# A change to a kernel

A Trainium2 kernel in raw Bass. Each change is traced through the code before it is run; then its result is given, and at the end why.

## The inputs

From the reference program:

~~~python
D_MODEL = 1024
BATCH = 1
SEQ = 256
DEPTH = 2
GRID_W = 64
N_Q_HEADS = 8
N_KV_HEADS = 2
HEAD_DIM = 64
Q_BLOCK = 128
ROPE_THETA = 10000.0
ATTN_WIDTH = N_Q_HEADS * HEAD_DIM
KV_WIDTH = N_KV_HEADS * HEAD_DIM
SGU_GROUPS = 8
SGU_WIDTH = 512
SGU_GROUP_DIM = SGU_WIDTH // SGU_GROUPS
SGU_CHUNK = 128
Q_END = ATTN_WIDTH
K_END = Q_END + KV_WIDTH
V_END = K_END + KV_WIDTH
Z_END = V_END + 2 * SGU_WIDTH
GA_END = Z_END + D_MODEL
IN_COLS = GA_END + D_MODEL
N_EXPERTS = 64
TOP_K = 8
N_GROUPS = 8
TOPK_GROUPS = 4
EXPERT_FF = 256
SHARED_FF = 256
ROUTED_SCALE = 2.5
MOE_BLOCK = 128
ALPHA = (2 * DEPTH) ** 0.25
BETA = (8 * DEPTH) ** -0.25
D_A = D_MODEL // 2
HEAD_A = 64
N_HEADS_A = D_A // HEAD_A
LORA_DECAY = 64
LORA_ICLR = 64
LORA_GATE = 128
N_DIR = 2
C_RWKV = 3 * D_A + N_DIR * LORA_DECAY + N_DIR * LORA_ICLR + LORA_GATE
RWKV_SPLITS = [D_A, 2 * D_A, 3 * D_A, 3 * D_A + N_DIR * LORA_DECAY,
               3 * D_A + N_DIR * LORA_DECAY + N_DIR * LORA_ICLR]
def setup_inputs(seed=0):
    out = dict(first_inputs(seed))
    for name, value in second_inputs(seed + 1).items():
        if name != "x":
            out[name + "_2"] = value
    return out
def setup_inputs(seed=0):
    import zlib
    import numpy as np
    out = dict(_drawn_inputs(seed))
    spreads = {}
    factors = {'q_scale': 8.0,
     'k_scale': 8.0,
     'sgu_ln_g': 7.632,
     'sgu_ln_b': 8.0,
     'b_spatial': 8.0,
     'norm_ffn1_2': 3.84,
     'k_k_2': 27.564,
     'ln_x_g_2': 24.168,
     'ln_x_b_2': 20.463,
     'q_gain_2': 5.321,
     'k_gain_2': 5.486,
     'subln_g_2': 14.353,
     'norm_ffn2_2': 5.274}
    for name, (base, spread) in spreads.items():
        noise = np.random.default_rng([zlib.crc32(name.encode()), seed]).standard_normal(out[name].shape)
        drawn = base * np.exp(spread * noise) if base else spread * noise
        out[name] = __import__('jax').numpy.asarray(drawn.astype(out[name].dtype))
    for name, factor in factors.items():
        out[name] = (out[name] * factor).astype(out[name].dtype)
    return out
~~~

## The kernel

This version passes the check below. Parts that the changes do not touch are left out, as marked.

~~~python
import math
from contextlib import ExitStack
import numpy as np
import concourse.bass as bass
from concourse import mybir
from concourse.alu_op_type import AluOpType as ALU
ACT = mybir.ActivationFunctionType
F32 = mybir.dt.float32
F32R = mybir.dt.float32r
AX = mybir.AxisListType.X
P = 128
D = 1024
S = 256
DT = D // P
MT = S // P
DEPTH = 2
BANK = 512
HD = 64
QH, KVH = 8, 2
QW, KVW = QH * HD, KVH * HD
QKW = QW + KVW
SGU = 512
SG = 8
SGD = SGU // SG
TOKC = QW + 2 * KVW + 2 * SGU
IN1 = TOKC + 2 * D
E, TOPK, NG, PG, KEEP_G = 64, 8, 8, 8, 4
OCT = 8
FF = 256
ROUTED_SCALE = 2.5
ALPHA = (2 * DEPTH) ** 0.25
ADA = 6 * D
MODS = ADA // P
ROWS = MODS + SG + DT
RW = 512
RT = RW // P
LORA = 64
CRW = 3 * RW + 4 * LORA + P
CT = CRW // P
CAT = 3 * RW
IN2 = CRW + CAT + 2 * D
DFF = 2816
STEPS = DFF // FF
CH = 64
NCH = S // CH
DECAY = 0.6065306597126334
BH = 4
CAP = 64
STATIC = E // 2
SPILL = S * TOPK // (CAP + 1)
SPILL_COLS = 32
PAIRS = STATIC + SPILL_COLS // 2
TURN_COLS = E + SPILL_COLS
A_SLOTS, A_W = 4, 4096
B_SLOTS, B_W = 4, 2048
NEG = -3.0e38
TAKEN = -3.3e38
def spread(ap, axis, n):
    a = ap.unsqueeze(axis)
    shape = list(a.shape)
    shape[axis] = n
    return a.broadcast_to(shape)
class Banks:
    def __init__(self, tensors, filled, freed):
        self.t, self.filled, self.freed = tensors, filled, freed
        self.count = [0] * len(tensors)
        self.claims = [0] * len(tensors)
        self.uses = {}
    def take(self, key, bank):
        assert key not in self.uses, key
        self.uses[key] = (bank, self.count[bank])
        self.count[bank] += 1
    def claim(self, pe, key):
        b, n = self.uses[key]
        assert self.claims[b] == n, key
        self.claims[b] += 1
        if n:
            pe.wait_ge(self.freed[b], n)
        return self.t[b]
    def fill(self, ins, key):
        ins.then_inc(self.filled[self.uses[key][0]], 1)
    def read(self, eng, key):
        b, n = self.uses[key]
        eng.wait_ge(self.filled[b], n + 1)
        return self.t[b]
    def free(self, ins, key):
        ins.then_inc(self.freed[self.uses[key][0]], 1)
    def evacuated(self, eng, key):
        b, n = self.uses[key]
        eng.wait_ge(self.freed[b], n + 1)
class Chain:
    def __init__(self, eng, sem):
        self.eng, self.sem, self.n = eng, sem, 0
    def mark(self, ins):
        self.n += 1
        ins.then_inc(self.sem, 1)
    def __call__(self, ins):
        self.mark(ins)
        self.eng.wait_ge(self.sem, self.n)
        return ins
class Splits:
    def __init__(self, nc, ctx, prefix):
        self.nc, self.ctx, self.prefix, self.twins = nc, ctx, prefix, {}
    def buffer(self, name, shape):
        at = self.nc.sbuf_base
        plain = self.ctx.enter_context(self.nc.sbuf_tensor(self.prefix + name, shape, F32))
        self.twin(plain[:], name, at)
        return plain
    def part(self, name, arena, at, lo, n):
        view = arena[:, lo:lo + n]
        self.twin(view, name, at + 4 * lo)
        return view
    def twin(self, view, name, at):
        assert at % 32 == 0
        n = 1
        for w in view.shape[1:]:
            n *= w
        twin = self.nc.alloc_sbuf_tensor_at(f"{self.prefix}{name}_parts", [P, n], F32R, offset=at)
        self.twins.setdefault(view.name, []).append((view.offset, n, twin))
    def __call__(self, ap):
        for lo, n, twin in self.twins[ap.name]:
            if lo <= ap.offset < lo + n:
                return bass.AP(twin, ap.offset - lo, [(n, P)] + list(ap.ap)[1:])
        raise KeyError(ap.name)
    def value(self, ap):
        return self(ap).bitcast(F32)
def first_block(nc, a, x_tok, consts):
    with ExitStack() as ctx:
        def sb(name, shape):
            return ctx.enter_context(nc.sbuf_tensor("f_" + name, shape, F32))
        parts_of = Splits(nc, ctx, "f_")
        def sem(name):
            return ctx.enter_context(nc.semaphore("f_" + name))
# ... lines 134 to 137 left out
        ARENA = 16384
        arena_at = nc.sbuf_base
        arena = sb("arena", [P, ARENA])
        chosen = ctx.enter_context(nc.sbuf_tensor("f_chosen", [P, SPILL_COLS], mybir.dt.int32))
# ... lines 142 to 159 left out
        def part(n):
            at[0] += n
            assert at[0] <= ARENA, at
            return arena[:, at[0] - n:at[0]]
# ... lines 164 to 194 left out
        pwT = arena[0:E, 10240:10240 + 2 * S]
        spill = arena[0:E, 11264:11264 + 4 + 3 * SPILL_COLS]
        iota_cap, iota_spill = consts["moe"][:, 0:CAP], consts["moe"][0:E, 64:96]
        earlier_e, row_of_e = consts["moe"][0:E, 96:160], consts["moe"][0:E, 160:161].broadcast_to([E, P])
# ... lines 199 to 203 left out
        sgu_ln = silu_g
        s_go = sem("layer_cleared")
        names = ["a_slot0", "a_slot1", "a_slot2", "a_slot3", "b_slot0", "b_slot1", "b_slot2",
                 "b_slot3", "early_summed", "late_summed", "early_used", "late_used", "pool_steps", "cond_ready", "mod_ready",
                 "rotated", "vln_ready", "gated_ready", "max_ready", "prob_ready", "merged", "var_ready",
                 "std_ready", "x_ready", "weights_ready", "dve_steps", "rows_landed", "x_high_ready", "x_low_ready",
                 "mask_ready", "places_ready", "spilled", "columns_ready", "chosen_ready", "shared_hidden", "shared_done", "sel_ready",
                 "silu_ready", "h_ready", "y_high_ready", "routed_done", "arrived"]
        names += [f"bank_filled{i}" for i in range(8)] + [f"bank_freed{i}" for i in range(8)]
        each = {n: sem(n) for n in names}
        nums = [s.num for s in each.values()]
        cleared = range(min(nums), max(nums) + 1)
        assert len(cleared) == len(nums) and s_go.num not in cleared
        params_landed, ln1_landed, ln2_landed = sem("params_landed"), sem("ln1_landed"), sem("ln2_landed")
        a_landed = [each[f"a_slot{i}"] for i in range(A_SLOTS)]
        b_landed = [each[f"b_slot{i}"] for i in range(B_SLOTS)]
        early_summed, late_summed = each["early_summed"], each["late_summed"]
        early_used, late_used = each["early_used"], each["late_used"]
        pool_steps = each["pool_steps"]
        mod_ready, rotated = each["mod_ready"], each["rotated"]
        vln_ready, gated_ready, max_ready = each["vln_ready"], each["gated_ready"], each["max_ready"]
        prob_ready, merged, var_ready = each["prob_ready"], each["merged"], each["var_ready"]
        std_ready, x_ready, weights_ready = each["std_ready"], each["x_ready"], each["weights_ready"]
        dve_steps, x_high_ready, x_low_ready = each["dve_steps"], each["x_high_ready"], each["x_low_ready"]
        mask_ready, places_ready, spilled = each["mask_ready"], each["places_ready"], each["spilled"]
        columns_ready, chosen_ready = each["columns_ready"], each["chosen_ready"]
        shared_hidden, shared_done, sel_ready = each["shared_hidden"], each["shared_done"], each["sel_ready"]
        silu_ready, h_ready = each["silu_ready"], each["h_ready"]
        y_high_ready, routed_done = each["y_high_ready"], each["routed_done"]
        spill_a, spill_b = [[sem(f"spill_{r}{j}") for j in range(2)] for r in "ab"]
        n_spilled = SPILL_COLS // 2
        arrived, cond_ready = each["arrived"], each["cond_ready"]
        rows_landed = each["rows_landed"]
        filled = [each[f"bank_filled{i}"] for i in range(8)]
        freed = [each[f"bank_freed{i}"] for i in range(8)]
        banks = Banks([ctx.enter_context(nc.psum_tensor(f"f_bank{i}", [P, BANK], F32)) for i in range(8)],
                      filled, freed)
        for b in range(4):
            banks.take(("xT", b), b)
        banks.take("cols", 5)
        banks.take("ada", 4)
        gemm = [("q", 0), ("q", 1), ("kv", 0), ("kv", 1), ("u", 0), ("u", 1), ("v", 0), ("v", 1)]
        for n, key in enumerate(gemm):
            banks.take(key, n % 4)
        banks.take("rest ada", 1)
        for g in range(4):
            banks.take(("gates", g), (0, 2, 3, 0)[g])
        for g in range(2):
            banks.take(("wsT", g), 4 + g)
        for g in range(3):
            banks.take(("qkT", g), (6, 7, 4)[g])
        for m in range(MT):
            banks.take(("sv", m), 2 + m)
        for h in range(QH + 1):
            if 1 <= h <= 4:
# ... lines 259 to 279 left out
        for g in range(2):
            banks.take(("gate2", g), g)
        banks.take(("g", "shared"), 4)
        banks.take("places", 6)
        banks.take(("u", "shared"), 5)
        banks.take("turned", 7)
        banks.take("before", 6)
        banks.take("spill", 7)
        for n in range(4):
            banks.take(("y", n), n)
        for b in range(2):
            for half in range(2):
                banks.take(("pick", b, half), 5)
        for b in range(PAIRS):
            banks.take(("up", b), 4)
            banks.take(("selT", b), 5)
            if b + 2 < PAIRS:
                banks.take(("pick", b + 2, 0), 5)
            banks.take(("hidT", b), 5)
            if b + 2 < PAIRS:
                banks.take(("pick", b + 2, 1), 5)
            for n in range(2):
                banks.take(("down", b, n), 6 + n)
        def spills(b):
            return b % 3 == 2
        def statics(slots, first, n):
            return sum(1 for t in range(n % slots, n + 1, slots) if t < first or not spills((t - first) // 2))
        def spill_pairs(b):
            return sum(1 for c in range(b) if spills(c))
        def columns(b):
            return E + 2 * spill_pairs(b) if spills(b) else 2 * (b - spill_pairs(b))
        n_ada, n_in = ADA // 512, 8
        third = n_ada // 3
        stream = [("ada", c) for c in range(third)]
        stream += [("in", 0), ("ada", 8), ("in", 1), ("in", 2), ("ada", 9), ("in", 3), ("in", 4), ("ada", 4),
                   ("in", 5), ("ada", 5), ("ada", 10), ("in", 6), ("ada", 6), ("in", 7), ("ada", 7), ("ada", 11)]
        assert len(stream) == n_ada + n_in and third == 4
        a_ada = [stream.index(("ada", c)) for c in range(n_ada)]
        a_in = [stream.index(("in", c)) for c in range(n_in)]
        a_wa = len(stream)
        a_wb, a_out, a_shared = a_wa + 1, a_wa + 2, a_wa + 4
        a_exp = a_shared + 1
        last_use = {a_in[c]: (name, 1) for c, name in enumerate(("q", "kv", "u", "v"))}
        last_use |= {a_in[4 + c]: ("gates", 2 * c + 1) for c in range(4)}
        last_use |= {a_wa: ("branch", DT - 1), a_wb: ("branch", DT - 1), a_out: ("out", 0, 1),
                     a_out + 1: ("out", 1, 1), a_shared: ("u", "shared")}
        def slotA(n):
            return ringA[:, n % A_SLOTS, :]
        def slotB(n):
            return ringB[:, n % B_SLOTS, :]
        def rows8(ap):
            return ap.rearrange("p (k c) -> p k c", k=DT)
        def sums_free(eng, c):
            if c >= 2 * third:
                if c >= 2 * third + 2:
                    eng.wait_ge(late_used, c - 2 - 2 * third + 1)
            elif c - 2 == third - 1:
                banks.read(eng, "ada")
            elif c >= 2:
                eng.wait_ge(early_used, c - 1 if c - 2 < third else c - 2)
        block = ctx.enter_context(nc.Block())
        def leave(eng, l):
            eng.nop().then_inc(arrived, 1)
            eng.wait_ge(s_go, l + 1)
        def on_all(src):
            return src.unsqueeze(0).broadcast_to([P] + list(src.shape))
        @block.sync
        def _(sp):
            with sp.Fori(0, DEPTH) as l:
                def slot_free(n):
                    old = n - A_SLOTS
                    if old in last_use:
                        banks.read(sp, last_use[old])
                    elif old >= 0:
                        c = stream[old][1]
                        sp.wait_ge(late_summed if c >= 2 * third else early_summed, c % (2 * third) + 1)
                def load(n, dst, src):
                    slot_free(n)
                    half = dst.shape[1] // 2
                    for h in range(2):
                        sp.dma_start(dst[:, h * half:(h + 1) * half], src[:, h * half:(h + 1) * half]
                                     ).then_inc(a_landed[n % A_SLOTS], 16)
                def load_ada(n, c):
                    load(n, rows8(slotA(n)),
                         a["w_ada"][l, :, c * 512:(c + 1) * 512].rearrange("(k p) c -> p k c", p=P))
                def row(dst, src):
                    sp.dma_start(dst, src).then_inc(rows_landed, 16)
# ... lines 367 to 370 left out
                for n, (kind, c) in enumerate(stream):
                    if kind == "ada":
                        load_ada(n, c)
                    else:
                        w = edges[c + 1] - edges[c]
                        load(n, rows8(slotA(n))[:, :, 0:w],
                             a["w_in"][l, :, edges[c]:edges[c + 1]].rearrange("(k p) c -> p k c", p=P))
                for n, name in ((a_wa, "w_branch_a"), (a_wb, "w_branch_b")):
                    load(n, slotA(n).rearrange("p (k c) -> p k c", k=4),
                         a[name][l].rearrange("(k p) c -> p k c", p=P))
                for c in range(2):
                    load(a_out + c, rows8(slotA(a_out + c)),
                         a["w_out"][l, :, c * 512:(c + 1) * 512].rearrange("(k p) c -> p k c", p=P))
                def gate_up_down(nA, nB, srcs):
                    gu = slotA(nA).rearrange("p (h k c) -> p h k c", h=2, k=DT)
                    for half in range(2):
                        sp.dma_start(gu[:, half], srcs[half].rearrange("(k p) c -> p k c", p=P)
                                     ).then_inc(a_landed[nA % A_SLOTS], 16)
                    yield
                    sp.dma_start(slotB(nB).rearrange("p (k c) -> p k c", k=2),
                                 srcs[2].rearrange("(k p) c -> p k c", p=P)
                                 ).then_inc(b_landed[nB % B_SLOTS], 16)
                    yield
# ... lines 394 to 396 left out
                def gate_up(turn, e):
                    if turn < A_SLOTS:
                        slot_free(a_exp + turn)
                    else:
                        banks.read(sp, ("up", (turn - A_SLOTS) // 2))
                    for half, name in enumerate(("w_gate", "w_up")):
                        sp.dma_start(slotA(a_exp + turn)[:, half * 2048:(half + 1) * 2048],
                                     a[name][l, e].rearrange("(p k) c -> p (k c)", p=P)
                                     ).then_inc(a_landed[(a_exp + turn) % A_SLOTS], 16)
                def down_rows(turn, e):
                    if turn == B_SLOTS - 1:
                        sp.wait_ge(shared_done, 1)
                    elif turn >= B_SLOTS:
                        banks.read(sp, ("down", (turn - B_SLOTS) // 2, 1))
                    sp.dma_start(slotB(1 + turn), a["w_down"][l, e].rearrange("(p k) c -> p (k c)", p=P)
                                 ).then_inc(b_landed[(1 + turn) % B_SLOTS], 16)
                for turn in (0, 1, 2):
# ... lines 414 to 416 left out
                for b in range(2, PAIRS + 1):
                    if b < PAIRS and not spills(b):
                        for j in range(2):
                            gate_up(2 * b + j, columns(b) + j)
                    if b - 1 >= 1 and not spills(b - 1):
                        for j in range(2):
                            if 2 * (b - 1) + j != 2:
                                down_rows(2 * (b - 1) + j, columns(b - 1) + j)
                sp.wait_ge(arrived, 4)
                sp.sem_clear(cleared)
                sp.nop().then_inc(s_go, 1)
        @block.gpsimd
        def _(pool):
            with pool.Fori(0, DEPTH) as l:
                def param(dst, src):
                    pool.dma_start(dst, src).then_inc(params_landed, 16)
# ... lines 433 to 441 left out
                for c in range(2 * third, n_ada):
                    n = a_ada[c]
                    pool.wait_ge(a_landed[n % A_SLOTS], 32 * (n // A_SLOTS + 1))
                    sums_free(pool, c)
                    w, out, engine = rows8(slotA(n)), late_sums[:, c % 2, :], nc.gpsimd
                    step(engine.tensor_scalar(out, w[:, 0, :], cond[:, 0:1], None, ALU.mult))
                    for k in range(1, DT):
                        part_ = late_part[:, k % 2, :]
                        step(engine.tensor_scalar(part_, w[:, k, :], cond[:, k:k + 1], None, ALU.mult))
                        last = engine.tensor_tensor(out, out, part_, ALU.add)
                        if k < DT - 1:
                            step(last)
                    last.then_inc(late_summed, 1)
                banks.read(pool, "rest ada")
                for half, name in enumerate(("ln1_g", "ln1_b")):
                    pool.dma_start(lnp[:, half, :], on_all(a[name][l])).then_inc(ln1_landed, 16)
                pool.wait_ge(x_ready, 1)
                for half, name in enumerate(("ln2_g", "ln2_b")):
                    pool.dma_start(lnp[:, half, :], on_all(a[name][l])).then_inc(ln2_landed, 16)
                def fetch(dst, name, turn, landed):
                    i = turn - E
                    pool.indirect_dma_start(
                        out=dst, out_offset=None, in_=a[name].rearrange("l e (p k) c -> (l e p) (k c)", p=P),
                        in_offset=bass.IndirectOffsetOnAxis(ap=chosen[:, i:i + 1], axis=0),
                        bounds_check=DEPTH * E * P - 1, oob_is_err=False).then_inc(landed, 16)
                pool.wait_ge(chosen_ready, 1)
                for b in filter(spills, range(PAIRS)):
                    banks.read(pool, ("up", b - 2))
                    for j in range(2):
                        n = a_exp + 2 * b + j
                        for half, name in enumerate(("w_gate", "w_up")):
                            fetch(slotA(n)[:, half * 2048:(half + 1) * 2048], name, columns(b) + j, spill_a[j])
                    banks.read(pool, ("down", b - 2, 1))
                    for j in range(2):
                        n = 1 + 2 * b + j
                        fetch(slotB(n), "w_down", columns(b) + j, spill_b[j])
                leave(pool, l)
        n_params = 16 * 7
        @block.tensor
        def _(pe):
            mm = nc.tensor.matmul
            turn = nc.tensor.transpose
            def landed(n):
                pe.wait_ge(a_landed[n % A_SLOTS], 32 * (n // A_SLOTS + 1))
            def to_features(name, src, n_banks):
                for b in range(n_banks):
                    ps = banks.claim(pe, (name, b))
                    for t in range(2):
                        for m in range(MT):
                            o = t * S + m * P
                            last = turn(ps[:, o:o + P], src[:, m, (2 * b + t) * P:(2 * b + t + 1) * P],
                                        ident[:, :])
                    banks.fill(last, (name, b))
            def gate_rows(name, first):
                for g in range(2):
                    ps = banks.claim(pe, (name, g))
                    for t in range(4):
                        j = first + 4 * g + t
                        last = mm(ps[:, t * P:(t + 1) * P], mod[:, j:j + 1].broadcast_to([P, P]),
                                  ident[:, :], start=True, stop=True)
                    banks.fill(last, (name, g))
            def hidden(ps, w):
                for t in range(2):
                    for k in range(DT):
                        last = mm(ps[:, t * S:(t + 1) * S], w[:, k, t * P:(t + 1) * P], hT[:, k, :],
                                  start=(k == 0), stop=(k == DT - 1))
                return last
            def pick(b, half):
                ps = banks.claim(pe, ("pick", b, half))
                if half == 0:
                    pe.wait_ge(sel_ready, b + 1)
                for q in range(4):
                    k = 4 * half + q
                    for m in range(MT):
                        for x, part in enumerate((x_high, x_low)):
                            last = mm(ps[:, q * P:(q + 1) * P], parts_of(part[:, m, k, :]),
                                      parts_of(sel[:, b % 4, m, :]), start=(m == 0 and x == 0),
                                      stop=(m == MT - 1 and x == 1))
                banks.fill(last, ("pick", b, half))
            def up(b):
                ps = banks.claim(pe, ("up", b))
                for half in range(2):
                    banks.evacuated(pe, ("pick", b, half))
                gu = []
                for j in range(2):
                    n = a_exp + 2 * b + j
                    if spills(b):
                        pe.wait_ge(spill_a[j], l * (32 * n_spilled) + 32 * (spill_pairs(b) + 1))
                    else:
                        pe.wait_ge(a_landed[n % A_SLOTS], 32 * statics(A_SLOTS, a_exp, n))
                    gu.append(slotA(n).rearrange("p (h k c) -> p h k c", h=2, k=DT))
                for k in range(DT):
                    for j in range(2):
                        last = mm(ps[j * CAP:(j + 1) * CAP, :].rearrange("p (h c) -> p h c", h=2),
                                  picked[:, b % 2, k, j * CAP:(j + 1) * CAP], gu[j][:, :, k, :],
                                  start=(k == 0), stop=(k == DT - 1))
                banks.fill(last, ("up", b))
            def down(b):
                banks.evacuated(pe, ("hidT", b))
                wd = []
                for j in range(2):
                    n = 1 + 2 * b + j
                    if spills(b):
                        pe.wait_ge(spill_b[j], l * (16 * n_spilled) + 16 * (spill_pairs(b) + 1))
                    else:
                        pe.wait_ge(b_landed[n % B_SLOTS], 16 * statics(B_SLOTS, 1, n))
                    wd.append(slotB(n).rearrange("p (k c) -> p k c", k=2))
                for n in range(2):
                    ps = banks.claim(pe, ("down", b, n))
                    for k in range(2):
                        for j in range(2):
                            last = mm(ps[j * CAP:(j + 1) * CAP, :], hidT[:, k, j * CAP:(j + 1) * CAP],
                                      wd[j][:, k, n * 512:(n + 1) * 512], start=(k == 0), stop=(k == 1))
                    banks.fill(last, ("down", b, n))
            def turn_selection(b):
                ps = banks.claim(pe, ("selT", b))
                for m in range(MT):
                    turn(ps[:, m * P:(m + 1) * P], parts_of.value(sel[:, b % 4, m, :]), ident[:, :])
                c = columns(b)
                for m in range(MT):
                    last = mm(ps[:, S:S + 2], parts_of.value(sel[:, b % 4, m, :]), weight_of[:, m, c:c + 2],
                              start=(m == 0), stop=(m == MT - 1))
                banks.fill(last, ("selT", b))
            def turn_hidden(b):
                ps = banks.claim(pe, ("hidT", b))
                pe.wait_ge(h_ready, b + 1)
                for k in range(2):
                    last = turn(ps[:, k * P:(k + 1) * P], h_tok[:, k, :], ident[:, :])
                banks.fill(last, ("hidT", b))
            def add_to_tokens(b, n, m):
                if m == 0:
                    banks.evacuated(pe, ("down", b, n))
                    if n == 0:
                        banks.evacuated(pe, ("selT", b))
                for part in (y_high, y_low):
                    last = mm(banks.t[2 * m + n][:, :], parts_of(selT[:, b % 2, m * P:(m + 1) * P]),
                              parts_of(part[:, n, :]), start=False, stop=False, skip_group_check=True)
                return last
            pe.wait_ge(consts["landed"], consts["count"])
            pe.wait_ge(consts["x_landed"], 32)
            with pe.Fori(0, DEPTH) as l:
# ... lines 583 to 600 left out
                def gate_columns(g):
                    w = rows8(slotA(a_in[4 + g // 2]))
                    if g % 2 == 0:
                        landed(a_in[4 + g // 2])
                    ps = banks.claim(pe, ("gates", g))
                    o = 2 * (g % 2) * P
                    banks.fill(hidden(ps, w[:, :, o:o + 2 * P]), ("gates", g))
# ... lines 608 to 611 left out
                for c, name in enumerate(("q", "kv", "u", "v")):
                    width = 2 * KVW if name == "kv" else 512
                    w = rows8(slotA(a_in[c]))
                    landed(a_in[c])
                    for m in range(MT):
# ... lines 617 to 692 left out
                for t in range(DT):
                    ps = banks.claim(pe, ("branch", t))
                    for half, (n, src) in enumerate(((a_wa, oaT), (a_wb, obT))):
                        w = slotA(n).rearrange("p (k c) -> p k c", k=4)
                        for k in range(4):
                            last = mm(ps[:, half * S:(half + 1) * S], w[:, k, t * P:(t + 1) * P], src[:, k, :],
# ... lines 699 to 703 left out
                for n in range(2):
                    w = rows8(slotA(a_out + n))
                    landed(a_out + n)
                    for m in range(MT):
# ... lines 708 to 730 left out
                landed(a_shared)
                shared = slotA(a_shared).rearrange("p (h k c) -> p h k c", h=2, k=DT)
                ps = banks.claim(pe, ("g", "shared"))
                banks.fill(hidden(ps, shared[:, 0]), ("g", "shared"))
# ... lines 735 to 762 left out
                ps = banks.claim(pe, "spill")
                one_of, counts = spill[:, 4:4 + SPILL_COLS], spill[:, 4 + SPILL_COLS:4 + 2 * SPILL_COLS]
                for m in range(MT):
                    o = m * SPILL_COLS
                    mm(ps[:, o:o + SPILL_COLS], pwT[:, m * P:(m + 1) * P], one_of, start=True, stop=False)
                    mm(ps[:, o:o + SPILL_COLS], minus_cap, counts, start=False, stop=True)
                for m in range(MT):
                    o = (2 + m) * SPILL_COLS
                    mm(ps[:, o:o + SPILL_COLS], pwT[:, S + m * P:S + (m + 1) * P], one_of, start=True, stop=True)
                banks.fill(mm(ps[:, 4 * SPILL_COLS:5 * SPILL_COLS], row_of_e, one_of, start=True, stop=True), "spill")
                for half in range(2):
                    pick(1, half)
                pe.wait_ge(b_landed[0], 16)
                pe.wait_ge(shared_hidden, 1)
                wd = slotB(0).rearrange("p (k c) -> p k c", k=2)
                for m in range(MT):
                    for n in range(2):
# ... lines 780 to 810 left out
            def roots(n, width):
                act.wait_ge(var_ready, n)
                f(small[:, 32:32 + width], small[:, 0:width], ACT.Sqrt).then_inc(std_ready, 1)
            def modulate(name, bank, shift, scale):
                ps = banks.read(act, (name, bank))
                for t in range(2):
                    j = 2 * bank + t
                    last = f(hT[:, j, :], ps[:, t * S:(t + 1) * S], ACT.Identity,
                             bias=mod[:, shift + j:shift + j + 1], scale=modp1[:, scale + j:scale + j + 1])
                banks.free(last, (name, bank))
            def take(key, dst, view, func=ACT.Copy):
                banks.free(f(dst, view(banks.read(act, key)), func), key)
            def take_picked(b, half):
                take(("pick", b, half), picked[:, b % 2, 4 * half:4 * half + 4, :],
                     lambda ps: ps[:, :].rearrange("p (k s) -> p k s", k=4))
# ... lines 826 to 841 left out
                def take_gates(g):
                    take(("gates", g), gates[:, 2 * g:2 * g + 2, :],
                         lambda ps: ps[:, :].rearrange("p (t s) -> p t s", t=2), ACT.Sigmoid)
# ... lines 845 to 908 left out
        def _(dve):
# ... lines 910 to 914 left out
            with dve.Fori(0, DEPTH) as l:
                step = Chain(dve, dve_steps)
                def modulate(name, bank, shift, scale):
                    ps = banks.read(dve, (name, bank))
                    for t in range(2):
                        j = 2 * bank + t
                        last = ts(hT[:, j, :], ps[:, t * S:(t + 1) * S], modp1[:, scale + j:scale + j + 1],
                                  mod[:, shift + j:shift + j + 1], ALU.mult, ALU.add)
                    banks.free(last, (name, bank))
                def select(b):
                    c = columns(b)
                    out = parts_of(sel[:, b % 4, :, :]).rearrange("p m (j s) -> p m j s", j=2)
                    tt(out, spread(spread(iota_cap, 1, 2), 1, MT), spread(place_of[:, :, c:c + 2], 3, CAP),
                       ALU.is_equal).then_inc(sel_ready, 1)
                def split_down(b, n):
                    dve.wait_ge(y_high_ready, 2 * b + n + 1)
                    ps = banks.t[6 + n]
                    banks.free(tt(parts_of(y_low[:, n, :]), ps[:, :], parts_of.value(y_high[:, n, :]),
                                  ALU.subtract), ("down", b, n))
                def take_gate(name):
                    for g in range(2):
                        ps = banks.read(dve, (name, g))
                        banks.free(v.tensor_copy(gate_b[:, g * 512:(g + 1) * 512], ps[:, :]), (name, g))
                    for g in range(2):
                        banks.evacuated(dve, (name, g))
                def residual(ps, m, n, done):
                    t = tmp[:, 512 * n:512 * (n + 1)] if done is not None else \
                        silu_g[:, n, :]
                    xs = x_tok[:, m, n * 512:(n + 1) * 512]
                    gated = tt(t, ps[:, :], gate_b[:, n * 512:(n + 1) * 512], ALU.mult)
                    if done is None:
                        step(gated)
                    else:
                        banks.free(gated, done)
                        banks.evacuated(dve, done)
                    step(v.scalar_tensor_tensor(xs, xs, ALPHA, t, ALU.mult, ALU.add))
# ... lines 951 to 974 left out
                def sum_chunk(c):
                    n = a_ada[c]
                    dve.wait_ge(a_landed[n % A_SLOTS], 32 * (n // A_SLOTS + 1))
                    sums_free(dve, c)
                    w, out = rows8(slotA(n)), sums[:, c % 2, :]
                    last = ts(out, w[:, 0, :], cond[:, 0:1], None, ALU.mult)
                    for k in range(1, DT):
                        step(last)
                        last = v.scalar_tensor_tensor(out, w[:, k, :], cond[:, k:k + 1], out, ALU.mult, ALU.add)
                    last.then_inc(early_summed, 1)
                for c in range(third):
                    sum_chunk(c)
                def take_mod(n):
                    name, c0, c1 = (("ada", 0, 4 * third), ("rest ada", 4 * third, MODS))[n]
                    ps = banks.read(dve, name)
                    banks.free(tt(mod[:, c0:c1], ps[:, 0:c1 - c0], cols[:, c0:c1], ALU.add), name)
                    banks.evacuated(dve, name)
                    ts(modp1[:, c0:c1], mod[:, c0:c1], 1.0, None, ALU.add).then_inc(mod_ready, 1)
                    dve.wait_ge(mod_ready, n + 1)
# ... lines 994 to 996 left out
                NH = QH + KVH
# ... lines 998 to 1122 left out
                def r(n):
                    return router[:, n, :]
                def groups(ap):
                    return ap.rearrange("p (g e) -> p g e", e=PG)
                def tokens(ap):
                    return ap.rearrange("p (m e) -> p m e", m=MT)
# ... lines 1129 to 1173 left out
                ps = banks.read(dve, "before")
                one_of, counts, since = [spill[:, 4 + n * SPILL_COLS:4 + (n + 1) * SPILL_COLS] for n in range(3)]
                banks.free(v.tensor_copy(spill[:, 3:4], ps[0:E, 0:1]), "before")
                banks.evacuated(dve, "before")
# ... lines 1178 to 1187 left out
                for n, dst in enumerate((place_of, weight_of)):
                    v.tensor_copy(dst[:, :, E:TURN_COLS],
                                  ps[:, n * 64:(n + 1) * 64].rearrange("p (m e) -> p m e", m=MT))
                banks.free(ts(chosen[:, :], ps[:, 128:128 + SPILL_COLS], first_row[:, :], None, ALU.add), "spill")
                banks.evacuated(dve, "spill")
                dve.nop().then_inc(chosen_ready, 1)
# ... lines 1194 to 1222 left out
def second_block(nc, a, x_tok, consts):
    with ExitStack() as ctx:
        def sb(name, shape):
            return ctx.enter_context(nc.sbuf_tensor("s_" + name, shape, F32))
        parts_of = Splits(nc, ctx, "s_")
        def sem(name):
            return ctx.enter_context(nc.semaphore("s_" + name))
# ... lines 1230 to 1240 left out
        ARENA = 29072
# ... lines 1242 to 1264 left out
        def view(lo, n, dims=None, **kw):
            assert lo + n <= ARENA, (lo, n)
            ap = arena[:, lo:lo + n]
            return ap.rearrange(dims, **kw) if dims else ap
# ... lines 1269 to 1291 left out
        AR = view(base + 1024, 2048, "p (t r s) -> p t r s", r=2, s=S)
# ... lines 1293 to 1295 left out
        SA = view(base + 4096, 1024, "p (m c) -> p m c", m=MT)
# ... lines 1297 to 1299 left out
        MRB = view(base + 8192, 2048, "p (q u t) -> p q u t", q=RT, u=4)
        MRK = view(base + 10240, 2048, "p (q u t) -> p q u t", q=RT, u=4)
# ... lines 1302 to 1306 left out
        XAT = view(base + 15360, 1024, "p (q s) -> p q s", q=RT)
        Y = view(base + 16384, 1024, "p (m c) -> p m c", m=MT)
# ... lines 1309 to 1317 left out
        yT = view(base + 6144, 2048, "p (t s) -> p t s", s=S)
        s_go = sem("layer_cleared")
        params_landed, tables_landed = sem("params_landed"), sem("tables_landed")
        names = ["a_slot0", "a_slot1", "a_slot2", "b_slot0", "b_slot1", "b_slot2", "b_slot3",
                 "squares_ready", "var_ready", "std_ready", "xn_ready", "x_ready", "down_done",
# ... lines 1323 to 1327 left out
        names += [f"bank_filled{i}" for i in range(8)] + [f"bank_freed{i}" for i in range(8)]
        each = {n: sem(n) for n in names}
        nums = [s.num for s in each.values()]
        cleared = range(min(nums), max(nums) + 1)
# ... lines 1332 to 1349 left out
        banks = Banks([ctx.enter_context(nc.psum_tensor(f"s_bank{i}", [P, BANK], F32)) for i in range(8)],
                      filled, freed)
        LEVELS = 5
        scan_order = [list(range(NCH)), list(range(NCH))[::-1]]
        def take_ffn(f):
            for b in range(4):
                banks.take(("xT", f, b), b)
            if f == 0:
                banks.take("cols", 7)
            for n in range(4):
                banks.take(("y", f, n), n)
            for s in range(STEPS):
                banks.take(("g", f, s), 4 + 2 * (s % 2))
                banks.take(("u", f, s), 5 + 2 * (s % 2))
# ... lines 1364 to 1444 left out
        ffn_first = {0: 0, 2: a_ffn2}
        def slotA(n):
            return ringA[:, n % slots_A, :]
        def rows8(ap):
            return ap.rearrange("p (k c) -> p k c", k=DT)
        def slotB(n):
            return ringB[:, n % B_SLOTS, :].rearrange("p (k c) -> p k c", k=2)
        def pair_of(ps):
            return ps[:, :].rearrange("p (t s) -> p t s", t=2)
        block = ctx.enter_context(nc.Block())
        def leave(eng, l):
            eng.nop().then_inc(arrived, 1)
            eng.wait_ge(s_go, l + 1)
        @block.sync
        def _(sp):
            with sp.Fori(0, DEPTH) as l:
                def slot_free(n):
                    if n >= slots_A:
                        banks.read(sp, last_use[n - slots_A])
                def load(n, dst, src):
                    slot_free(n)
                    half = dst.shape[1] // 2
                    for h in range(2):
                        sp.dma_start(dst[:, h * half:(h + 1) * half], src[:, h * half:(h + 1) * half]
                                     ).then_inc(a_landed[n % slots_A], 16)
                def load_up(f, s):
                    w = a[("ffn1_in_2", None, "ffn2_in_2")[f]]
                    n = ffn_first[f] + s
                    slot_free(n)
                    gu = slotA(n).rearrange("p (h k c) -> p h k c", h=2, k=DT)
                    for h in range(2):
                        c = h * DFF + s * FF
                        sp.dma_start(gu[:, h], w[l, :, c:c + FF].rearrange("(k p) c -> p k c", p=P)
                                     ).then_inc(a_landed[n % slots_A], 16)
                def load_down(f, s):
                    w = a[("ffn1_out_2", None, "ffn2_out_2")[f]]
                    if s >= B_SLOTS:
                        sp.wait_ge(down_done, (f // 2) * (STEPS - 1) + s - B_SLOTS + 1)
                    sp.dma_start(slotB(s), w[l, s * FF:(s + 1) * FF, :].rearrange("(k p) c -> p k c", p=P)
                                 ).then_inc(b_landed[s % B_SLOTS], 16)
                def row(dst, src):
                    sp.dma_start(dst, src).then_inc(rows_landed, 16)
# ... lines 1487 to 1501 left out
                for c, (lo, hi) in enumerate(chunks):
                    load(a_at + c, rows8(slotA(a_at + c))[:, :, 0:hi - lo],
                         a["w_in_2"][l, :, lo:hi].rearrange("(k p) c -> p k c", p=P))
                for b in range(2):
                    load(a_wa + b, slotA(a_wa + b).rearrange("p (k c) -> p k c", k=4),
                         a["w_branch_2"][l, b].rearrange("(k p) c -> p k c", p=P))
                for c in range(2):
                    load(a_out + c, rows8(slotA(a_out + c)),
                         a["w_out_2"][l, :, c * 512:(c + 1) * 512].rearrange("(k p) c -> p k c", p=P))
                load_up(2, 0)
# ... lines 1512 to 1526 left out
                def param(dst, src):
                    pool.dma_start(dst, src).then_inc(params_landed, 16)
                def on_all(src):
                    return src.unsqueeze(0).broadcast_to([P] + list(src.shape))
# ... lines 1531 to 1542 left out
        def _(pe):
            mm = nc.tensor.matmul
            turn = nc.tensor.transpose
            def landed(n):
                pe.wait_ge(a_landed[n % slots_A], 32 * (n // slots_A + 1))
            def to_features(key, src, n_banks):
                for b in range(n_banks):
                    ps = banks.claim(pe, (*key, b))
                    for t in range(2):
                        for m in range(MT):
                            o = t * S + m * P
                            last = turn(ps[:, o:o + P], src[:, m, (2 * b + t) * P:(2 * b + t + 1) * P],
                                        ident[:, :])
                    banks.fill(last, (*key, b))
            def hidden(ps, w, n=2):
                for t in range(n):
                    for k in range(DT):
                        last = mm(ps[:, t * S:(t + 1) * S], w[:, k, t * P:(t + 1) * P], hT[:, k, :],
                                  start=(k == 0), stop=(k == DT - 1))
                return last
            def split_hidden(ps, w, high, turns=None):
                for t in range(2):
                    cs_ = slice(t * P, (t + 1) * P)
                    for k in range(DT):
                        if turns is not None and t == 0 and k % 2 == 0:
                            pe.wait_ge(hT_split, turns + k // 2 + 1)
                        for x, (wx, hx) in enumerate(((high, hT_high), (high, hT), (w, hT_high))):
                            last = mm(ps[:, t * S:(t + 1) * S], parts_of(wx[:, k, cs_]),
                                      parts_of(hx[:, k, :]), start=(k == 0 and x == 0),
                                      stop=(k == DT - 1 and x == 2))
                return last
            def ffn(f, l):
# ... lines 1575 to 1583 left out
                for s in range(STEPS + 1):
                    if s < STEPS:
                        n = ffn_first[f] + s
                        pe.wait_ge(lowA_ready, (f // 2) * STEPS + s + 1)
                        gu, gu_high = [w.rearrange("p (h k c) -> p h k c", h=2, k=DT)
                                       for w in (slotA(n), highA[:, s % 2, :])]
                        for half, name in enumerate("gu"):
                            ps = banks.claim(pe, (name, f, s))
# ... lines 1592 to 1872 left out
        def _(act):
            f = nc.scalar.activation
            root_count = [0]
            def roots(width):
                root_count[0] += 1
                act.wait_ge(var_ready, root_count[0])
                f(small[:, 32:32 + width], small[:, 0:width], ACT.Sqrt).then_inc(std_ready, 1)
            def take(key, dst, view_, func=ACT.Copy, **kw):
                banks.free(f(dst, view_(banks.read(act, key)), func, **kw), key)
            def split_up(k, s):
                n = ffn_first[k] + s
                act.wait_ge(a_landed[n % slots_A], 32 * (n // slots_A + 1))
                if s >= 2:
                    banks.read(act, ("u", k, s - 2))
                f(parts_of(highA[:, s % 2, :]), slotA(n), ACT.Copy).then_inc(highA_ready, 1)
            def split_down(k, s):
                fills = s // B_SLOTS + 1 + (k // 2) * ((STEPS - 1 - s % B_SLOTS) // B_SLOTS + 1)
                act.wait_ge(b_landed[s % B_SLOTS], 16 * fills)
                if s >= 2:
                    act.wait_ge(down_done, (k // 2) * (STEPS - 1) + s - 1)
                f(parts_of(highB[:, s % 2, :]), ringB[:, s % B_SLOTS, :], ACT.Copy).then_inc(highB_ready, 1)
# ... lines 1894 to 1915 left out
            def ffn(k):
                for s in range(STEPS):
                    split_down(k, s)
                    if s + 1 < STEPS:
                        split_up(k, s + 1)
                    if s >= 2:
                        banks.evacuated(act, ("u", k, s - 2))
                    take(("g", k, s), silu_g[:, s % 2, :], lambda ps: ps[:, :], ACT.Silu)
# ... lines 1924 to 2019 left out
            def mask(n, *lead):
                ap = masks[:, n, :]
                for k in lead:
                    ap = spread(ap, 1, k)
                return ap
# ... lines 2025 to 2027 left out
                def root(width):
                    root_count[0] += 1
                    dve.wait_ge(std_ready, root_count[0])
                    return step(v.reciprocal(small[:, 64:64 + width], small[:, 32:32 + width]))
                def variance(out, in_, scale, eps):
                    ts(out, in_, scale, eps, ALU.mult, ALU.add).then_inc(var_ready, 1)
# ... lines 2034 to 2061 left out
                def split_up(k, s):
                    w = slotA(ffn_first[k] + s)
                    dve.wait_ge(highA_ready, (k // 2) * STEPS + s + 1)
                    tt(parts_of(w), w, parts_of.value(highA[:, s % 2, :]), ALU.subtract).then_inc(lowA_ready, 1)
                def split_down(k, s):
                    w = ringB[:, s % B_SLOTS, :]
                    dve.wait_ge(highB_ready, (k // 2) * STEPS + s + 1)
                    tt(parts_of(w), w, parts_of.value(highB[:, s % 2, :]), ALU.subtract).then_inc(lowB_ready, 1)
# ... lines 2070 to 2355 left out
def program(nc, a, out):
    with ExitStack() as ctx:
        def sb(name, shape):
            return ctx.enter_context(nc.sbuf_tensor(name, shape, F32))
        x_tok = sb("x_tok", [P, MT, D])
        consts = {
# ... lines 2362 to 2366 left out
            "landed": ctx.enter_context(nc.semaphore("constants_landed")),
            "x_landed": ctx.enter_context(nc.semaphore("x_landed")),
            "count": 5 * 16,
        }
        stored = ctx.enter_context(nc.semaphore("out_stored"))
# ... lines 2372 to 2374 left out
            def _(sp):
                for m in range(MT):
                    sp.dma_start(x_tok[:, m, :], x_v[:, m, :]).then_inc(consts["x_landed"], 16)
                for name in ("ident", "cos", "sin", "jlt", "moe"):
                    sp.dma_start(consts[name][:, :, :] if name in ("cos", "sin") else consts[name][:, :],
                                 a["const_" + name]).then_inc(consts["landed"], 16)
# ... lines 2381 to 2384 left out
            def _(sp):
                sp.dma_start(out[0].rearrange("(m p) d -> p m d", p=P), x_tok[:, :, :]).then_inc(stored, 16)
                sp.wait_ge(stored, 16)
def shape_constants():
# ... lines 2389 to 2393 left out
    def by_token(x):
        return np.ascontiguousarray(x.reshape(MT, P, -1).transpose(1, 0, 2), np.float32)
    g = np.arange(NG)
    earlier = np.tile((g[None, :] < g[:, None]).astype(np.float32).reshape(1, NG * NG), (P, 1))
# ... lines 2398 to 2431 left out
def kernel(**inputs):
# ... lines 2433 to 2437 left out
    tensors = {name[3:] if name.startswith("in_") else name:
               nc.dram_tensor(name, value.shape, F32, kind="ExternalInput").ap() for name, value in arrays.items()}
    tensors["w_scratch"] = nc.dram_tensor("w_scratch", (E, S), F32, kind="Internal").ap()
    out = nc.dram_tensor("out", (1, S, D), F32, kind="ExternalOutput").ap()
# ... lines 2442 to 2445 left out
~~~

## The check

Each version is built for the chip and then run in the instruction-level simulator with its race detector on. The run must end, and the outputs must be finite and agree with the reference within bounds. A version can fail by a data race, a semaphore race, a deadlock, NaN or inf, wrong values, a read of memory that it has not written, or a refusal by the build. The simulator fills memory that was never written with NaN and refuses most reads of bytes that still belong to an earlier tile.

## Change 1, to the kernel above

~~~diff
--- before.py
+++ after.py
@@ -301,7 +301,7 @@
             for n in range(2):
                 banks.take(("down", b, n), 6 + n)
         def spills(b):
-            return b % 3 == 2
+            return b >= STATIC
         def statics(slots, first, n):
             return sum(1 for t in range(n % slots, n + 1, slots) if t < first or not spills((t - first) // 2))
         def spill_pairs(b):
~~~

### Trace

1. The diff has one hunk. In `spills(b)`, `return b % 3 == 2` becomes `return b >= STATIC`. It alters which pairs are gathered by `fetch` on GpSimd and which are loaded by `sp`. Through `statics`, `spill_pairs` and `columns` it touches `ringA` and `ringB` slots, `a_landed`, `b_landed`, `spill_a`, `spill_b`, and the column order of `select` and `turn_selection`. No buffer, shape or bank changes.

2. Do the counts still fit? `SPILL` = 2048 // 65 = 31, `SPILL_COLS` = 32, `STATIC` = 32, `PAIRS` = 32 + 16 = 48. Before, spills were 2, 5, ..., 47, which is 16 pairs. Now they are 32, ..., 47, also 16. `n_spilled` = 16, so the per-layer bases `l * (32 * n_spilled)` and `l * (16 * n_spilled)` still hold.

3. Columns: static pair 0 gives 0, pair 2 gives 4, pair 31 gives 62. Spill pair 32 gives 64, pair 33 gives 66, pair 47 gives 94. Each of the 96 columns of `TURN_COLS` is used once, so the selection sum is the same set of terms.

4. Static slot counts: `statics(A_SLOTS, a_exp, n)` now counts every earlier turn of the slot, and `sp` loads every one of turns 0 to 63. The loop at b = 2 now calls `gate_up(4, 4)` and `gate_up(5, 5)`, each after `banks.read(sp, ("up", 0))`. At b = 3 it loads turns 6 and 7 after up 1, then down turns 4 and 5 after `("down", 0, 1)`. At b = 32 only `down_rows(62, 62)` and `(63, 63)` remain. The loads agree with the wait values. The prelude after `for turn in (0, 1, 2)` is left out, but pairs 0 and 1 were static before as well.

5. Can `sp` and `pe` block each other? Gate loads of b wait for up b-2, and down loads of b-1 wait for down b-3. Both targets lie earlier in the pair sequence than their consumers. Pool has the same shape: pair 33 needs up 31, and issues after its wait on down 30. Nothing printed shows up 33 ahead of down 30; the PE pair loop itself is left out. No cycle is visible.

6. Are slots overwritten early? Pair 32 uses the slots of pair 30, and Pool runs `banks.read(pool, ("up", b - 2))` before the gate gathers and `("down", b - 2, 1)` before the down gather. Pair 33 waits on 31 likewise. Those reads close the write-after-read on `ringA` and `ringB`.

7. Does each wait on `spill_a[j]` still name one pair's increments? The semaphore is chosen by j only: two semaphores for all pairs. For l = 0, up(32) waits for 32, up(33) for 64. Pool at b = 32 issues two gathers per j, each +16. At b = 33 it waits only for up 31 and (from the prior trip) down 30, then issues two more gathers on the same `spill_a[j]`. Neither wait shows that pair 32's gathers have landed, nor that `pe` has passed up(32)'s wait.

8. So the gathers of pairs 32 and 33 can be in flight together. The Trainium skill's page "DMA: Bandwidth & Descriptors" says the 16 engines finish independently, and that with two DMAs in flight on one semaphore the wait may pass on the later DMA's increments; it asks for one semaphore per in-flight slot. The value 32 can be reached with part of pair 32 missing and part of pair 33 counted. Queue order on Pool does not repair this, since that page gives no completion order across engines.

9. Was the old spacing closed? Pair 5 followed pair 2 after `("up", 3)` was read. Up 3 comes after up 2 on `pe`, and up 2 had already waited for all 32. With adjacent pairs that link is gone.

10. `spill_b[j]` has the same fault: pair 33's down gather is issued after down 31, while down(32) waits for 16. Pair 32's gather and pair 33's gather both feed that count. The static ring does not share this: `a_landed[n % A_SLOTS]` is per slot, and its next load follows the matmul that consumed the previous one.

11. Weighing: arithmetic, columns, slot reuse and progress hold. The first fault met is the wait on `spill_a[j]` at up(32), which increments of pair 33 can satisfy. A consequent read of `slotA` before its data landed would be a data race, but it stems from the ambiguous semaphore wait. The forecast is a semaphore race at the adjacent spill pairs.

Verdict before the run: it fails with a semaphore race (chance of passing: 8 in 100).

### Result

The version failed with a semaphore race.

~~~text
SemaphoreRace: PE (I-5084) waits for semaphore $165 f_spill_a0 >= 32, which can be met by Pool (I-1106) (incremented it to 16), Pool (I-1109) (incremented it to 32) and also by Pool (I-1126) (incremented it to 48), Pool (I-1129) (incremented it to 64): on hardware the wait may pass after either.
~~~

## Trying a fix

Steps 7, 8 and 10 already found this: PE waits on `f_spill_a0` for 32, pair 32's two increments, while Pool's I-1126 and I-1129 are pair 33's. `spill_b` shares the slip. Separate semaphores by pair parity suffice, since pair b+2 gathers only after pair b's matmuls.

~~~diff
--- before.py
+++ after.py
@@ -231,6 +231,6 @@
         silu_ready, h_ready = each["silu_ready"], each["h_ready"]
         y_high_ready, routed_done = each["y_high_ready"], each["routed_done"]
-        spill_a, spill_b = [[sem(f"spill_{r}{j}") for j in range(2)] for r in "ab"]
-        n_spilled = SPILL_COLS // 2
+        spill_a, spill_b = [[sem(f"spill_{r}{j}") for j in range(4)] for r in "ab"]
+        n_spilled = SPILL_COLS // 4
         arrived, cond_ready = each["arrived"], each["cond_ready"]
         rows_landed = each["rows_landed"]
@@ -471,9 +471,10 @@
                         n = a_exp + 2 * b + j
                         for half, name in enumerate(("w_gate", "w_up")):
-                            fetch(slotA(n)[:, half * 2048:(half + 1) * 2048], name, columns(b) + j, spill_a[j])
+                            fetch(slotA(n)[:, half * 2048:(half + 1) * 2048], name, columns(b) + j,
+                                  spill_a[2 * (b % 2) + j])
                     banks.read(pool, ("down", b - 2, 1))
                     for j in range(2):
                         n = 1 + 2 * b + j
-                        fetch(slotB(n), "w_down", columns(b) + j, spill_b[j])
+                        fetch(slotB(n), "w_down", columns(b) + j, spill_b[2 * (b % 2) + j])
                 leave(pool, l)
         n_params = 16 * 7
@@ -527,5 +528,6 @@
                     n = a_exp + 2 * b + j
                     if spills(b):
-                        pe.wait_ge(spill_a[j], l * (32 * n_spilled) + 32 * (spill_pairs(b) + 1))
+                        pe.wait_ge(spill_a[2 * (b % 2) + j],
+                                   l * (32 * n_spilled) + 32 * (spill_pairs(b) // 2 + 1))
                     else:
                         pe.wait_ge(a_landed[n % A_SLOTS], 32 * statics(A_SLOTS, a_exp, n))
@@ -543,5 +545,6 @@
                     n = 1 + 2 * b + j
                     if spills(b):
-                        pe.wait_ge(spill_b[j], l * (16 * n_spilled) + 16 * (spill_pairs(b) + 1))
+                        pe.wait_ge(spill_b[2 * (b % 2) + j],
+                                   l * (16 * n_spilled) + 16 * (spill_pairs(b) // 2 + 1))
                     else:
                         pe.wait_ge(b_landed[n % B_SLOTS], 16 * statics(B_SLOTS, 1, n))
~~~

Each semaphore now serves eight pairs a layer, so `n_spilled` is 8 and `spill_pairs(b) // 2` counts earlier pairs of the same parity. Pair 34's gathers follow the fills of up 32 and down 32, hence PE's waits for pair 32. Four more semaphores are a small addition. The remaining risk is a left-out use of `n_spilled` or `spill_a`, or another ordering fault hidden behind the first; neither looks likely. Chance of passing: 85 in 100.

The patched version passed the check.

The pass confirms the cause, and the two semaphore sets cure the fault: the pairs in flight together no longer share a count, and no wait was added, so neighbouring pairs' gathers may still overlap. It costs four more semaphores and gives up nothing of the change. The `spill_b` hunks were not tested apart from the `spill_a` ones. The patched version was not run on a chip.

## Why change 1 failed

The deciding rule is on the Trainium skill's page "DMA: Bandwidth & Descriptors": SDMA engines finish independently, so with two in-flight DMAs on one semaphore, a wait that counts only the earlier one can pass early on increments of the later one. Before the change, pair 5's gathers followed `("up", 3)` and `("down", 3, 1)`, which PE fills after pair 2's waits. That page reports stale data on trn2, so a chip could read stale weights too; this kernel on a chip was not run.

The trace in hindsight. The forecast was right. Steps 7 and 8 decided it, and step 9 names the protection that was lost. Step 10's second fault on `spill_b` is not in the message; by the code it is real, since pair 33's down gather waits on nothing later than down 31, and the patched version removes it with the same alternation. Steps 4 and 5 rested partly on the left-out prelude and PE pair loop. The patched version keeps `b >= STATIC` and ran to its end in the simulator, which settles the deadlock doubt there.

To carry over. When a change alters the order or spacing of DMAs that share a semaphore, check that whatever permits the next DMA also implies that the previous wait on that semaphore has passed, or that the increments which that wait counts have all arrived; slot-free waits two pairs back do not cover a semaphore shared by consecutive pairs.
